# A change to a kernel

A Trainium2 kernel in raw Bass. Each change is traced through the code before it is run; then its result is given, and at the end why.

## The inputs

From the reference program:

~~~python
D_MODEL = 1024
BATCH = 1
SEQ = 1024
DEPTH = 1
DEC_BATCH = 1
DEC_SEQ = 512
PAST_LEN = 128
D_S5 = D_MODEL // 2
S5_GROUP = 16
S5_GROUPS = D_S5 // S5_GROUP
S5_STATE = 64
N_DIR = 2
D_CONV = D_MODEL // 2
CONV_WIDTH = 3
N_MEM = 256
XATTN_HEADS = 4
XATTN_HEAD_DIM = D_MODEL // XATTN_HEADS
D_FF = -(-8 * D_MODEL // (3 * 256)) * 256
N_GATES = 2
D_IN = D_S5 + 3 * D_CONV + N_GATES * D_MODEL
EPS = 1e-6
DT_MIN = 1e-3
DT_MAX = 1e-1
kernel_name = "hybrid_s5_shortconv_memxattn_encoder"
~~~

The reference program's inputs, by name, type and shape:

~~~text
x_prompt: float32 [1, 1024, 1024]
x_sample: float32 [1, 512, 1024]
mem_prompt: float32 [1, 256, 1024]
mem_sample: float32 [1, 256, 1024]
norm_mix_g: float32 [1, 1024]
w_in: float32 [1, 1024, 4096]
b_gate: float32 [1, 2048]
s5_a_re: float32 [1, 2, 32, 64]
s5_a_im: float32 [1, 2, 32, 64]
s5_log_dt: float32 [1, 2, 32]
s5_b_re: float32 [1, 2, 32, 64, 16]
s5_b_im: float32 [1, 2, 32, 64, 16]
s5_c_re: float32 [1, 2, 32, 16, 64]
s5_c_im: float32 [1, 2, 32, 16, 64]
s5_d: float32 [1, 512]
w_glu_a: float32 [1, 512, 1024]
w_glu_b: float32 [1, 512, 1024]
conv_w: float32 [1, 3, 512]
w_conv_out: float32 [1, 512, 1024]
w_o: float32 [1, 1024, 1024]
norm_xattn_g: float32 [1, 1024]
norm_mem_g: float32 [1, 1024]
w_q: float32 [1, 1024, 1024]
w_kv: float32 [1, 1024, 2048]
w_xo: float32 [1, 1024, 1024]
norm_ffn_g: float32 [1, 1024]
w_gate_up: float32 [1, 1024, 5632]
w_down: float32 [1, 2816, 1024]
norm_final_g: float32 [1024]
~~~

## The kernel

This version passes the check below. Parts that the changes do not touch are left out, as marked.

~~~python
import math
import concourse.bass as bass
from concourse import mybir
F32 = mybir.dt.float32
F32R = mybir.dt.float32r
I32 = mybir.dt.int32
ALU = mybir.AluOpType
ACT = mybir.ActivationFunctionType
AX = mybir.AxisListType
P = 128
D = 1024
KT = D // P
T_PROMPT, T_SAMPLE = 1024, 512
T = T_PROMPT + T_SAMPLE
BLK = 512
NB = T // BLK
# ... lines 17 to 25 left out
GROUPS, GP, NS = 32, 16, 64
GD = 2 * GROUPS
# ... lines 28 to 35 left out
RING = 6
STAGES = [("kv", 16, 1), ("u", 4, 3), ("conv", 12, 3), ("co", 4, 6), ("gate", 16, 3), ("glu", 8, 6),
          ("wo", 8, 3), ("q", 8, 3), ("xo", 16, 2)]
SLOT0, RES0 = {}, {}
_n = _q = 0
for _name, _slots, _per in STAGES:
    SLOT0[_name], RES0[_name] = _n, _q
    _n += _slots
    _q += _slots * _per
SLOT0["ffn"], RES0["ffn"] = _n, _q
CHUNKS = FT // 2
GRP, HB = T // 2, T // 4
RINGF, RAWS = 6, 3
G_STEPS = FT
G_ENTRIES, G_RAWS = 7 * FT + 4 * CHUNKS, 6 * CHUNKS
PAIR0 = 14
SIDE = 2
STAGE0 = SIDE
FFN_W = SLOT0["xo"] + KT
XO_SLOTS = 2 * KT
Y_SPLITS = (GROUPS // 4, 3 * GROUPS // 8, GROUPS // 2 - 1)
B11, T2, B21, T3, T1, T4, B22 = range(7)
STAGED = (T1, B11, T3, B22, T2, B21, T4)
OPIECES = (((0, 0, BLK, 0),), ((0, BLK, GRP, 0), (1, 0, 2 * BLK - GRP, GRP - BLK)), ((1, 2 * BLK - GRP, GRP, 0),))
PRODUCTS = ((0, B11), (1, T2), (0, B21), (1, T3), (2, T1), (3, T4), (2, B22))
LOG2E = 1.4426950408889634
LN2_HI, LN2_LO = 0.693359375, -2.12194440e-4
QUAD = 4
WROW = 20 * GP
SCAN_STEPS = NCP
ROUND = 12582912.0
TWO_PI = (6.28125, 0.0019350051879882812, 3.0199159819185e-07)
class Count:
    def __init__(self, sem):
        self.sem, self.n, self.raised = sem, 0, 0
    def up(self, ins, k=1):
        ins.then_inc(self.sem, k)
        self.n = self.n + k
        self.raised += k
        return self.n
    def enter(self, i, each):
        self.base, self.each, self.raised = self.n, each, 0
        self.n = self.base + i * each
    def leave(self, times):
        assert self.raised == self.each, (self.raised, self.each)
        self.n = self.base + times * self.each
def build(nc, io, scratch):
    base = 2048
    assert nc.sbuf_base <= base
# ... lines 85 to 105 left out
    s5d = keep("s5d", [GROUPS])
# ... lines 107 to 127 left out
    BX, BY, CX, CY, BBX, BBY = (at(n, 36 + 2 * i, [GROUPS, GP]) for i, n in
# ... lines 129 to 142 left out
    U = at("U", 49, [GROUPS, NC])
# ... lines 144 to 150 left out
    GS = at("GS", 77, [T])
    WO, ML = [at("WO0", 83, [QUAD, 2, P])], [at(f"ML{q}", 87 + 2 * q, [QUAD, P]) for q in range(2)]
    YHL = at("YHL", 0, [2, HT, T], F32R)
    YH1 = at("YH1", 73, [2, T], F32R)
    G1L, G2L = at("G1L", 48, [2, T]), at("G2L", 60, [2, T])
    COL = [at(f"COL{n}", kb, [T]) for n, kb in enumerate((0, 24))]
    SB = at("SB", 85, [T])
    HR = at("HR", 0, [KT, T])
    SQ2 = at("SQ2", 48, [2, T])
    ACC2 = at("ACC2", 82, [T])
    NT = at("NT", 88, [BLK])
    QS = at("QS", 66, [2, T])
    XR = at("XR", 66, [2, T])
    KL = at("KL", 48, [2, 2, M2])
    VL = at("VL", 56, [2, 2, 4, P])
    PB = at("PB", 64, [2, 4, NMEM])
    PT = at("PT", 72, [2, 2, BLK])
    QL = at("QL", 80, [2, 2, BLK])
# ... lines 169 to 175 stand in the diff
    XF = [low(f"XF{n}", 12 * n + 6, [HT, HB]) for n in range(7)]
    AF = low("AF", 84, [2, 2, GRP], F32R)
    RINGS = (96, 104, 112, 100, 108, 116)
    EH = [low(f"EH{n}", kb, [BLK], F32R) for n, kb in enumerate(RINGS)]
    EL = [low(f"EL{n}", kb + 2, [BLK], F32R) for n, kb in enumerate(RINGS)]
    SW = [at(f"SW{n}", 48 + 2 * n, [BLK]) for n in range(4)]
    UP1, UP2 = at("UP1", 56, [HB]), at("UP2", 57.5, [HB])
    RAW = [at(f"RAW{n}", 60 + 4 * n, [SLOTW]) for n in range(RAWS)]
    RAWX = at("RAWX", 88.5, [SLOTW])
    S1T, U2T, U3T, G2T, SG1, SG2 = (at(n, 72 + 1.5 * i, [HB]) for i, n in
                                    enumerate(("S1T", "U2T", "U3T", "G2T", "SG1", "SG2")))
    FA, FS = at("FA", 82, [GRP]), at("FS", 85, [GRP])
    FSQ = low("FSQ", 0, [2, KT, HB])
    FACC = low("FACC", 24, [2, HB])
    ON = [low(f"ON{g}", 48 * g, [2, KT, GRP], F32R) for g in range(2)]
    SQX = at("SQX", 72, [2, GRP])
    XT1, XT4, XB22 = (at(n, 75 + 6 * i, [HT, HB]) for i, n in enumerate(("XT1", "XT4", "XB22")))
    SF = [at(f"SF{n}", 81 + 1.5 * n, [HB]) for n in range(5)]
    SL = [at(f"SL{n}", 81 + 1.5 * n, [HB], F32R) for n in range(5)]
    SH = [at(f"SH{n}", 88.5 + 1.5 * n, [HB], F32R) for n in range(3)]
    XD = nc.dram_tensor("scratch_XD", (7, 2, P, HT, HB), F32).ap()
    U_d, CO_d, G_d, V_d, W_d, BB_d, L_d, M_d, Y_d, KV_d, Q_d = (
# ... lines 198 to 201 left out
    PS = [nc.alloc_psum_tensor(f"bank{i}", [P, BLK], F32) for i in range(8)]
    sem = {}
    def S(name):
        if name not in sem:
            sem[name] = nc.alloc_semaphore(name)
        return sem[name]
# ... lines 208 to 210 left out
    whi, wlo = S("weights_hi"), S("weights_lo")
    res, evac = S("results"), S("evacuated")
    def loop(eng, times):
        return eng.Fori(0, times)
# ... lines 215 to 220 left out
    def bank(q):
        return PS[(q - RES0["u"]) % RING]
# ... lines 223 to 227 left out
    def y_part(low, k):
        return YHL[:, low, k] if k > 1 else YH1[:, low] if k else XN[:, low, KT - 1]
# ... lines 230 to 247 left out
    def operand(kind, rg, ru):
        gate, up = raw_tile(rg), raw_tile(ru)
        return (gate[:, 0:BLK], SW[1][:], gate[:, BLK:], SW[2][:], SW[0][:], up[:, BLK:], SW[3][:])[kind]
    def down_operand(m, rd):
        return RAW[(rd + m // 2) % RAWS][:, m % 2 * BLK:(m % 2 + 1) * BLK]
    def one(a, i):
        return a[:, i] if isinstance(i, int) else a[:, bass.ds(i, 1)].rearrange(
            {3: "p o a -> p (o a)", 4: "p o a b -> p (o a) b"}[len(a.shape)])
    def tile_of(a, i):
        return a[i] if isinstance(i, int) else a[bass.ds(i, 1)].rearrange("o p t -> p (o t)")
    @block.sync
    def _(sp):
        def weights(n, parity, i=0):
            if not (isinstance(i, int) and n + 2 * i < 2):
                sp.wait_ge(wlo, n - 1 + 2 * i)
            sp.dma_start(WR[:, parity, :], tile_of(io["W_all"], n + 2 * i)).then_inc(raw[parity], 16)
        weights(0, 0)
        for k in range(0, KT, 2):
            sp.dma_start(MEM[:, k:k + 2, :], io["memT"][:, k:k + 2, :]).then_inc(S(f"mem_in{k // 2}"), 16)
        weights(1, 1)
        weights(2, 0)
# ... lines 269 to 276 left out
        weights(3, 1)
# ... lines 278 to 289 left out
        for n in range(2, 2 * KT):
            weights(n + 2, n % 2)
# ... lines 292 to 302 left out
        for j in range(4):
            weights(SLOT0["u"] + j + 2, j % 2)
            sp.wait_ge(evac, RES0["u"] + NB * (j + 1))
            sp.dma_start(U_d[j * P:(j + 1) * P], UB[:, j % 2]).then_inc(S(f"u_stored{j % 2}"), 16)
        with loop(nc.sync, 6) as i:
            for par in range(2):
                weights(SLOT0["conv"] + par + 2, par, i)
# ... lines 310 to 320 left out
        for j in range(4):
            weights(SLOT0["co"] + j + 2, j % 2)
# ... lines 323 to 349 left out
        for par in range(2):
            s5a_loads(par, par)
        for par in range(2):
            store_lags(par, par)
        with nc.sync.Fori(1, 7) as i:
            for par in range(2):
                s5a_loads(2 * i + par, par)
                store_lags(2 * i + par, par)
        for par in range(2):
            store_lags(14 + par, par)
        for par in range(2):
            sp.wait_ge(S(f"lags_stored{par}"), 8 * 16)
        for s in range(C):
            sp.dma_start(M_d[GP * s:GP * (s + 1)],
                         L_d[:, :, (C - 1 - s) * GP:(C - 1 - s) * GP + P]).then_inc(S("m_stored"), 16)
        def load_wo(q):
            sp.dma_start(WO[q][:].rearrange("p g d c -> p g (d c)"),
                         W_d[:, QUAD * q:QUAD * (q + 1), GP:GP + 2 * P]).then_inc(s5b_in(q), 16)
        def load_ml(q):
            sp.dma_start(ML[q][:], M_d[:, QUAD * q:QUAD * (q + 1), :]).then_inc(s5b_in(q), 16)
        sp.wait_ge(S("m_stored"), 128)
        sp.wait_ge(S("states_bwd"), 16)
# ... lines 372 to 387 stand in the diff
            k, half = q // 2, q % 2
            sp.wait_ge(S(f"y_stored{q % 4}"), 16 * (q // 4 + 1))
            for g in range(4 * half, 4 * half + 4):
                sp.dma_start(YL[GP * g:GP * (g + 1), k], y_rows[8 * k + g]).then_inc(S(f"y_in{k}"), 16)
        for q in range(GROUPS // QUAD):
            load_y(q)
        def glu_loads(j):
            b = j % 2
            if j >= 2:
                sp.wait_ge(S("merged_lo"), NB * (j - 1))
            for dst, src in ((COL[b][:], CO_d[j]), (G2L[:, b], G_d[KT + j]), (G1L[:, b], G_d[j])):
                sp.dma_start(dst, src).then_inc(S(f"glu_in{b}"), 16)
        glu_loads(0)
        for j in range(KT):
            weights(SLOT0["glu"] + j + 2, j % 2)
            if j + 1 < KT:
                glu_loads(j + 1)
        sp.wait_ge(S("merged_lo"), NB * KT)
        for k in range(2):
            sp.dma_start(XR[:, k, :], io["xT"][k]).then_inc(S(f"xr_in{k}"), 16)
        def wo(i, more_x):
            for par in range(2):
                weights(SLOT0["wo"] + par + 2, par, i)
                if more_x:
                    sp.wait_ge(evac, RES0["wo"] + NB * (par + 1) + 2 * NB * i)
                    sp.dma_start(XR[:, par, :], tile_of(io["xT"], 2 * i + par + 2)).then_inc(S(f"xr_in{par}"), 16)
        with loop(nc.sync, 3) as i:
            wo(i, True)
        wo(3, False)
        def queries(i):
            for par in range(2):
                weights(SLOT0["q"] + par + 2, par, i)
                sp.wait_ge(evac, RES0["q"] + NB * (par + 1) + 2 * NB * i)
                sp.dma_start(tile_of(Q_d, 2 * i + par), QS[:, par, :]).then_inc(S(f"q_stored{par}"), 16)
# ... lines 422 to 431 left out
        for par in range(2):
# ... lines 433 to 441 left out
        for par in range(2):
# ... lines 443 to 450 left out
        def xo_weights(j):
            sp.wait_ge(wlo, SLOT0["xo"] + j - 1)
            sp.dma_start(WR[:, j % 2, :], io["W_all"][SLOT0["xo"] + j % KT]).then_inc(raw[j % 2], 16)
        def raw_load(r, slot, used):
            if used is not None:
                sp.wait_ge(S("entry_lo"), used)
# ... lines 457 to 505 left out
    def _(pool):
# ... lines 507 to 515 left out
        for par in range(2):
# ... lines 517 to 531 left out
        for out, src, n, sign, down in ((PVR, PR, C, 1.0, 0), (PVI, PI, C, plus, 0),
                                        (PWR, PR, NPOW, minus, 1), (PWI, PI, NPOW, -1.0, 1)):
            for d in range(2):
                a = src[:, 0:n, d * GROUPS:(d + 1) * GROUPS]
                then(nc.gpsimd.tensor_scalar(out[:, 0:n, d * GROUPS:(d + 1) * GROUPS],
# ... lines 537 to 540 left out
        for d in range(2):
# ... lines 542 to 548 left out
            cr, ci = (a[:, d * GROUPS:(d + 1) * GROUPS].unsqueeze(2).to_broadcast([P, GROUPS, GP])
                      for a in (CR, CIS))
            bt = TX[:, 0:GROUPS * GP].rearrange("p (g q) -> p g q", q=GP)
# ... lines 552 to 561 left out
            with loop(nc.gpsimd, 4) as i:
                step.enter(i, 8)
                for par in range(2):
                    g0 = 8 * i + 4 * par
                    made = 16 * d + 4 * i + 2 * par
                    def powers(a, n):
                        a = a[:, 0:n, bass.ds(d * GROUPS + g0, 4)]
# ... lines 569 to 592 left out
        with loop(nc.gpsimd, 4) as i:
# ... lines 594 to 604 left out
    def _(pe):
        def product(out, w, x, first, last, onto=False):
            pe_mm = nc.tensor.matmul
            pe_mm(out, w[1], x[0], start=first, stop=False, skip_group_check=onto)
            pe_mm(out, w[0], x[1], start=False, stop=False, skip_group_check=onto)
            return pe_mm(out, w[0], x[0], start=False, stop=last, skip_group_check=onto)
        def wts(par, c):
            return WHI[:, par, c * P:(c + 1) * P], WLO[:, par, c * P:(c + 1) * P]
        def xin(k, b):
            return XN[:, 0, k, blk(b)], XN[:, 1, k, blk(b)]
        def dense(q, i, each, par, tiles, ins):
            for r, (cols, b) in enumerate((t, b) for t in tiles for b in range(NB)):
                pe.wait_ge(evac, q + r - RING + 1 + each * i)
                for k, c in enumerate(cols):
                    last = product(bank(q + r)[:], wts(par, c), ins(k, b), k == 0, k == len(cols) - 1)
                last.then_inc(res, 1)
        def last_pair(name, norm):
            q = RES0[name] + NB * (KT - 2)
            pe.wait_ge(wlo, SLOT0[name] + KT - 1)
            dense(q, 0, 0, 0, K8, xin)
            q += NB
            pe.wait_ge(wlo, SLOT0[name] + KT)
            for k in range(KT):
                for b in range(NB):
                    if k == 0:
                        pe.wait_ge(evac, q + b - RING + 1)
                    last = product(bank(q + b)[:], wts(1, k), xin(k, b), k == 0, k == KT - 1)
                    if k == KT - 1:
                        last.then_inc(res, 1)
                if k < KT - 1:
                    last.then_inc(S("xn_free"), 1)
        def slots(name, times, tiles, ins, first=0):
            per = NB * len(tiles)
            with nc.tensor.Fori(first, times) as i:
                for par in range(2):
                    pe.wait_ge(wlo, SLOT0[name] + par + 1 + 2 * i)
                    dense(RES0[name] + per * par, i, 2 * per, par, tiles, ins)
        K8 = [list(range(KT))]
        K4 = [list(range(HT)), list(range(HT, 2 * HT))]
        def first_pair(name, ready, norm=None):
            q = RES0[name]
            pe.wait_ge(wlo, SLOT0[name] + 1)
            pe.wait_ge(evac, q - 4 if name == "u" else q + NB - RING)
            for k in range(KT):
                pe.wait_ge(*ready(k))
                for b in range(NB):
                    last = product(bank(q + b)[:], wts(0, k), xin(k, b), k == 0, k == KT - 1)
                    if k == KT - 1:
                        last.then_inc(res, 1)
            if norm is not None:
                sums(norm, ACC2, range(2))
            pe.wait_ge(wlo, SLOT0[name] + 2)
            q += NB
            for b in range(NB):
                pe.wait_ge(evac, q + b - RING + 1)
                for k in range(KT):
                    last = product(bank(q + b)[:], wts(1, k), xin(k, b), k == 0, k == KT - 1)
                last.then_inc(res, 1)
                if norm is not None and b == 0:
                    sums(norm, ACC2, range(2, NB))
        def first_half_pair(name, ready, ins):
            q = RES0[name]
            pe.wait_ge(wlo, SLOT0[name] + 1)
            pe.wait_ge(evac, q)
            for k in range(HT):
                if k < HT - 1:
                    pe.wait_ge(*ready(k, NB - 1 if name == "co" else 0))
                for n in range(2 * NB):
                    if k == HT - 1 and n < NB:
                        pe.wait_ge(*ready(k, n))
                    if k == 0 and name == "glu" and n == 4:
                        pe.wait_ge(S("y_made"), GROUPS // 2)
                    last = product(bank(q + n)[:], wts(0, n // NB * HT + k), ins(k, n % NB), k == 0, k == HT - 1)
                    if k == HT - 1:
                        last.then_inc(res, 1)
            pe.wait_ge(wlo, SLOT0[name] + 2)
            dense(q + 2 * NB, 0, 0, 1, K4, ins)
        def sums(norm, acc, blocks=range(NB)):
# ... lines 683 to 691 left out
        def key(n):
            pe.wait_ge(wlo, n + 1)
            if n >= 4:
                pe.wait_ge(evac, n - 3)
            for k in range(KT):
                if n == 0:
                    pe.wait_ge(S("mem_lo"), k + 1)
                last = product(key_bank(n)[:], wts(n % 2, k), (MN[:, 0, k, :], MN[:, 1, k, :]), k == 0, k == KT - 1)
            last.then_inc(res, 1)
        def value(half, j):
            par = j % 2
            pe.wait_ge(wlo, KT + 4 * half + j + 1)
            for m in range(M2 // P):
# ... lines 705 to 707 left out
                for kk in range(2):
                    k, cols = 2 * j + kk, slice(kk * BLK, (kk + 1) * BLK)
                    last = product(PS[4 * half + m][:], (MN[:, 0, k, rows], MN[:, 1, k, rows]),
                                   (WHI[:, par, cols], WLO[:, par, cols]), k == 0, k == KT - 1)
            last.then_inc(res, 1)
# ... lines 713 to 735 left out
        slots("u", 2, K8, xin, first=1)
        slots("conv", 6, K8, xin)
        cin = lambda k, b: (CIN[:, k, 0, blk(b)], CIN[:, k, 1, blk(b)])
        first_half_pair("co", lambda k, b: (S("cin_lo"), NB * k + 1 + b), cin)
        slots("co", 2, K4, cin, first=1)
        pe.wait_ge(evac, RES0["gate"] - 5)
        def s5a(i):
            for par in range(2):
# ... lines 744 to 748 left out
                if not isinstance(i, int):
# ... lines 750 to 761 left out
                if not isinstance(i, int):
                    pe.wait_ge(S("h_fwd"), 4 * (it - 1))
                    pe.wait_ge(S("h_bwd"), 4 * (it - 1))
                elif par == 0:
                    pe.wait_ge(S("u_in"), 128)
                    pe.wait_ge(evac, RES0["gate"])
                for g in range(2):
                    u = one(U, 2 * it + g)
                    last = nc.tensor.matmul(PS[2 + par][:, g * NC:(g + 1) * NC], VT[:, par, 2 * g * P:(2 * g + 1) * P],
                                            u, start=True, stop=True)
                last.then_inc(S("states_fwd"), 1)
                for g in range(2):
                    u = one(U, 2 * it + g)
                    out = PS[4 + par][:, g * NC:(g + 1) * NC]
                    w = VT[:, par, (2 * g + 1) * P:(2 * g + 2) * P]
                    last = nc.tensor.matmul(out, w, u, start=True, stop=True)
                last.then_inc(S("states_bwd"), 1)
        s5a(0)
        with nc.tensor.Fori(1, 8) as i:
            s5a(i)
        pe.wait_ge(S("v_staged"), 16)
        pe.wait_ge(S("h_fwd"), 60)
        pe.wait_ge(wlo, SLOT0["gate"] + 1)
        dense(RES0["gate"], 0, 0, 0, K8, xin)
        pe.wait_ge(S("h_fwd"), 64)
# ... lines 787 to 793 stand in the diff
            for g in range(QUAD):
                it = 2 * q + g // 2
                if g % 2 == 0 and it == 2:
                    pe.wait_ge(evac, RES0["glu"])
                if g % 2 == 0 and it >= 4:
                    pe.wait_ge(S("y_made"), it - 3)
                out = PS[4 + (it + 2) % 4][:, g % 2 * NC:(g % 2 + 1) * NC]
                nc.tensor.matmul(out, ML[q][:, g, :], U[:, QUAD * q + g, :], start=True, stop=False)
                for d in (1, 0):
                    for c0, n, slot in ((0, NCP, 0), (NCP, NCS, SLOT_S)):
                        o = out[:, c0:c0 + n]
                        h = H[:, slot // 2:(slot + n) // 2, d * GROUPS + QUAD * q + g, :]
                        last = nc.tensor.matmul((o[:, ::-1] if d else o).rearrange("p (s t) -> p s t", t=2),
                                                WO[q][:, g, d, :], h, start=False, stop=d == 0 and c0 > 0)
                if g % 2:
                    last.then_inc(S("s5_out"), 1)
        yin = lambda k, b: (y_part(0, k)[:, blk(b)], y_part(1, k)[:, blk(b)])
        pe.wait_ge(S("y_made"), GROUPS // 2 - 2)
        first_half_pair("glu", lambda k, b: (S("y_lo"), k + 1 + b), yin)
        slots("glu", 4, K4, yin, first=1)
        first_pair("wo", lambda k: (S("merged_lo"), NB * (k + 1)))
        slots("wo", 3, K8, xin, first=1)
        last_pair("wo", 1)
        first_pair("q", lambda k: (S("hn_lo"), k + 1), 1)
        slots("q", 4, K8, xin, first=1)
# ... lines 819 to 856 left out
        def xo_part(j, b, ks):
            g = j // KT
            for k in ks:
                last = product(xo_bank(j, b), wts(j % 2, k), (ON[g][:, 0, k, acol(b)], ON[g][:, 1, k, acol(b)]),
                               k == 0, k == KT - 1)
            if k == KT - 1:
                last.then_inc(res, 1)
# ... lines 864 to 868 left out
        for n in range(HEADS * NB):
# ... lines 870 to 872 left out
            else:
                if n == HEADS * NB - 2:
                    pe.wait_ge(wlo, SLOT0["xo"] + 1)
# ... lines 876 to 883 left out
        for j in range(1, XO_SLOTS):
# ... lines 885 to 890 left out
            pe.wait_ge(wlo, SLOT0["xo"] + j + 1)
# ... lines 892 to 900 left out
        def ffn_step(n, p, s, g, first=False, side=False):
            for j, (bk, op) in enumerate(PRODUCTS):
# ... lines 903 to 906 left out
                pe.wait_ge(S("entry_lo"), n + j + 1)
                if first and g:
                    pe.wait_ge(S(f"xop_in{op}"), 32)
                if first and g == 0:
                    pe.wait_ge(S("x_ready"), j + 1)
                if j == 0 and not (first and g == 0):
                    pe.wait_ge(S("silu"), 2 * s - 1)
                if j == 1 and not (first and g == 0):
# ... lines 915 to 919 left out
                if j == 4 and not (first and g == 0):
                    pe.wait_ge(S("summed"), 5 * s)
                if j == 4 and first and g:
# ... lines 923 to 926 left out
                for a in range(HT):
                    last = product(PS[bk][:, 0:HB], factors((p + j) % RINGF, a), (XH[op][:, a, :], XL[op][:, a, :]),
                                   fresh and a == 0, a == HT - 1, not fresh)
                last.then_inc(S("products"), 1)
        def down(n, p, d):
            for m in range(4):
                pe.wait_ge(S("entry_lo"), n + m + 1)
                for k in range(2):
                    if m == 0:
                        pe.wait_ge(S("act_lo"), 4 * d + 2 * k + 2)
                    for r in range(4):
                        used = 4 * m + r - 3
                        if k == 0 and not (isinstance(d, int) and 16 * d + used <= 0):
                            pe.wait_ge(S("down_added"), 16 * d + used)
                        last = product(PS[4 + r][:, 0:HB], factors((p + m) % RINGF, 2 * (r // 2) + k),
# ... lines 942 to 944 left out
        def last_down(n, p, d):
            for b in range(2):
                for m in range(4):
                    pe.wait_ge(S("entry_lo"), n + m + 1)
                    for e in range(2):
# ... lines 950 to 952 left out
                        elif idx < RING:
                            pe.wait_ge(S("summed"), 5 * G_STEPS * (d // CHUNKS + 1))
                        else:
                            pe.wait_ge(S("down_added"), 16 * d + idx - RING + 1)
                        for k in range(2):
                            pe.wait_ge(S("act_lo"), 4 * d + 2 * k + b + 1)
                            last = product(PS[2 + (idx + 2) % RING][:, 0:HB], factors((p + m) % RINGF, 2 * e + k),
# ... lines 960 to 972 left out
        for g in range(2):
            n, s, d = G_ENTRIES * g, G_STEPS * g, CHUNKS * g
            ffn_step(n, 0, s, g, first=True)
# ... lines 976 to 989 left out
    def _(act):
        def copy(out, in_, scale=1.0):
            return nc.scalar.activation(out, in_, ACT.Copy, scale=scale)
        def hi(m, q, i=0, each=0, di=1):
            par = m % 2
            act.wait_ge(raw[par], 16 * (m // 2 + 1) + 16 * di * i)
            act.wait_ge(res, q + each * i)
# ... lines 997 to 999 left out
        def root(out, in_):
            return nc.scalar.activation(out, in_, ACT.Abs_reciprocal_sqrt, scale=1.0 / D, bias=epsc[:, 0:1])
# ... lines 1002 to 1052 left out
        with loop(nc.scalar, 2) as i:
# ... lines 1054 to 1073 left out
        with loop(nc.scalar, 2) as i:
            for par in range(2):
                hi_pair("co", i, 6, par)
        def states_away(it, src, d, signal):
            src = src[:, 0:2 * NC].rearrange("p (g c) -> p g c", g=2)
            for slot, n, c in ((0, NCP, 0), (SLOT_S, NCS, NCP)):
                for odd in range(2):
                    dst = states_of(d * GROUPS + 2 * it, slot, n, odd)
                    copy(dst, src[:, :, c + odd:c + n:2]).then_inc(signal, 1)
        def s5a(i):
            for par in range(2):
                it = 2 * i + par
                act.wait_ge(S("v_turned"), it + 1)
                if not isinstance(i, int):
# ... lines 1088 to 1096 left out
        def gate(i):
            for par in range(2):
                hi_pair("gate", i, NB, par)
                act.wait_ge(S("gate_stored"), 32 * i + 16 * par)
                copy(bcol[:, par:par + 1], bgate[:, bass.ds(2 * i + par, 1)]).then_inc(S("bias"), 1)
                act.wait_ge(S("bias"), 2 * i + par + 1)
                for b in range(NB):
                    n = NB * par + b
                    act.wait_ge(evac, RES0["gate"] + n + 1 + 2 * NB * i)
                    nc.scalar.activation(GS[:, blk(b)], TG[:, n % 2, :], ACT.Sigmoid, bias=bcol[:, par:par + 1]
                                         ).then_inc(S("gate_made"), 1)
        for par in range(2):
            act.wait_ge(S(f"lags_stored{par}"), 128)
        with loop(nc.scalar, 8) as i:
            gate(i)
        def y_split(k):
            act.wait_ge(S(f"y_in{k}"), 128)
            if k == 1:
                act.wait_ge(S("gate_stored"), 16 * 2 * KT)
            copy(y_part(0, k).rearrange("p (c t) -> p c t", t=C), YL[:, k].rearrange("p t c -> p c t")
                 ).then_inc(S("y_hi"), 1)
        for it in range(GROUPS // 2):
# ... lines 1119 to 1121 left out
            if it % 2:
                act.wait_ge(S("y_made"), it + 1)
                g = slice(QUAD * (it // 2), QUAD * (it // 2 + 1))
# ... lines 1125 to 1130 left out
        def glu(i):
            for par in range(2):
                j = 2 * i + par
                hi_pair("glu", i, 6, par)
                for b in range(NB):
                    act.wait_ge(evac, RES0["glu"] + 6 * par + b + 1 + 12 * i)
                    nc.scalar.activation(SB[:, blk(b)], SB[:, blk(b)], ACT.Sigmoid).then_inc(S("glu_gate"), 1)
                if isinstance(i, int) and par:
                    act.wait_ge(res, RES0["glu"] + 6 * KT)
# ... lines 1140 to 1143 left out
        with loop(nc.scalar, 3) as i:
            glu(i)
        glu(3)
        def residual(name, norm):
            def pair(i):
                for par in range(2):
                    j = 2 * i + par
                    hi_pair(name, i, NB, par)
                    act.wait_ge(evac, RES0[name] + NB * (par + 1) + 2 * NB * i)
                    if not isinstance(i, int):
                        act.wait_ge(S("squares_added"), KT * (norm - 1) + j - 1)
                        apart()
                    nc.scalar.activation(SQ2[:, par, :], one(HR, j), ACT.Square).then_inc(S("squares"), 1)
            pair(0)
            with nc.scalar.Fori(1, 3) as i:
                pair(i)
            hi_pair(name, 3, NB, 0)
            square(norm, KT - 2, RES0[name] + NB * (KT - 1), SQ2[:, 0, :])
            if norm == 1:
                hi_pair(name, 3, NB, 1)
        def square(norm, k, made, out):
            act.wait_ge(evac, made)
            if k >= 2:
                act.wait_ge(S("squares_added"), KT * (norm - 1) + k - 1)
            nc.scalar.activation(out, HR[:, k, :], ACT.Square).then_inc(S("squares"), 1)
        def split_residual(name, norm):
# ... lines 1170 to 1176 stand in the diff
                copy(XN[:, 0, k, :], HR[:, k, :], gain[:, k:k + 1]).then_inc(S("hn_hi"), 1)
            square(norm, KT - 1, RES0[name] + NB * KT, SQ2[:, 1, :])
            nxt = "q" if norm == 1 else "ffn"
            hi(SLOT0[nxt] + 1, RES0[nxt])
            roots(norm)
        residual("wo", 1)
        split_residual("wo", 1)
        hi_pair("q", 0, NB, 1)
        with nc.scalar.Fori(1, 4) as i:
            for par in range(2):
                hi_pair("q", i, NB, par)
        nc.scalar.activation(rcol[:, 0:1], epsc[:], ACT.Exp)
        act.wait_ge(S("q_stored0"), 64)
        def softmax(n):
            par = n % 2
            for lt in range(4):
                if lt % 2 == 0:
                    act.wait_ge(S("maxima"), 2 * n + lt // 2 + 1)
# ... lines 1195 to 1232 left out
        def ffn_step(n, p, s, odd, rg, ru, follow, rd, ng, nu, i, fresh=False, side=None, roots=None, close=False):
            for j in range(7):
                if close and j == 6:
# ... lines 1236 to 1239 left out
                if j == 0:
                    if not (isinstance(s, int) and s == 0):
# ... lines 1242 to 1252 left out
                elif follow == "S":
                    next_hi(j - 1, n + 6 + j, q, s + 1, ng, nu, i)
                elif j < 5:
                    down_hi(j - 1, n + 6 + j, q, rd, i)
                elif ng is not None:
                    next_hi(j - 5, n + 6 + j, q, s + 1, ng, nu, i)
# ... lines 1259 to 1264 left out
                if j == 6:
                    act.wait_ge(S("summed"), 5 * s + 5)
                    if not (isinstance(s, int) and s == 0):
                        act.wait_ge(S("acts"), 2 * s)
                    nc.scalar.activation(SG2[:], G2T[:], ACT.Silu).then_inc(S("silu"), 1)
        def down(n, p, s, d, ng, nu, i, side=None, stage=None):
            for m in range(4):
                act.wait_ge(S("down_made"), 16 * d + 4 * m + 4)
                next_hi(2 + m, n + 6 + m, (p + 6 + m) % RINGF, s, ng, nu, i)
                if side and m in (0, 2):
                    side_square(side[0], side[1] + m // 2)
                if stage is not None:
# ... lines 1277 to 1315 left out
        for j in range(XO_SLOTS):
# ... lines 1317 to 1329 left out
            if j == 14:
                x_hi(2)
                x_hi(3)
                act.wait_ge(wlo, SLOT0["xo"] + XO_SLOTS - 1)
                next_hi(0, 0, 0, 0, 0, 1, 0)
            if j == 15:
                act.wait_ge(res, RES0["ffn"] - 2)
                next_hi(1, 1, 1, 0, 0, 1, 0)
                next_hi(2, 2, 2, 0, 0, 1, 0)
                act.wait_ge(wlo, SLOT0["xo"] + XO_SLOTS)
                next_hi(3, 3, 3, 0, 0, 1, 0)
        act.wait_ge(res, RES0["ffn"])
# ... lines 1342 to 1344 left out
        for g in range(2):
# ... lines 1346 to 1348 left out
            def pair(i, last=False):
                q = r + 4 + 6 * i
                ffn_step(n + PAIR0 + 18 * i, 2, s + 2 + 2 * i, 0, q, q + 1, "D", q + 2, q + 4, q + 5, 0,
# ... lines 1352 to 1357 left out
                else:
                    ffn_step(n + PAIR0 + 11 + 18 * i, 1, s + 3 + 2 * i, 1, q + 4, q + 5, "D", q + 6,
                             q + 8 if g == 0 else None, q + 9, 0, close=True)
# ... lines 1361 to 1379 left out
    def _(dve):
# ... lines 1381 to 1387 left out
        def ts(out, a, s1, s2, op0, op1=None):
            then(V.tensor_scalar(out, a, s1, s2, op0, op1) if op1 is not None
                 else V.tensor_scalar(out, a, s1, None, op0))
        def lo(m, di_i=0):
            par = m % 2
            dve.wait_ge(whi, m + 1 + di_i)
            V.tensor_tensor(WLO[:, par, :], WR[:, par, :], WHI[:, par, :].bitcast(F32), ALU.subtract
                            ).then_inc(wlo, 1)
        def rest(out, full, part):
            return V.tensor_tensor(out, full, part.bitcast(F32), ALU.subtract)
        def newton(r, total, scratch):
            t = scratch[:, 0:r.shape[-1]]
            tt(t, r, r, ALU.mult)
            then(V.scalar_tensor_tensor(out=t, in0=total, scalar=D * EPS, in1=t, op0=ALU.add, op1=ALU.mult))
            ts(t, t, -0.5 / D, 1.5, ALU.mult, ALU.add)
# ... lines 1403 to 1472 left out
        def key_out(n):
            dve.wait_ge(res, n + 1)
# ... lines 1475 to 1477 left out
        def values_out(half):
            for m in range(M2 // P):
                n = KT + 4 * half + m
                dve.wait_ge(res, KT + 4 * (half + 1))
                if half:
                    dve.wait_ge(S(f"kv_stored{n % 2}"), 16 * (KT // 2 + 2))
                V.tensor_scalar(VVS[:, m, :], PS[4 * half + m][:], rcol[:, m:m + 1], None, ALU.mult).then_inc(evac, 1)
# ... lines 1485 to 1497 left out
        for k in range(KT):
            dve.wait_ge(S("mem_hi"), k + 1)
            V.scalar_tensor_tensor(out=MN[:, 1, k, :], in0=MEM[:, k, :], scalar=gains[:, 1, k:k + 1],
                                   in1=MN[:, 0, k, :].bitcast(F32), op0=ALU.mult, op1=ALU.subtract
                                   ).then_inc(S("mem_lo"), 1)
        lo(1)
        for k in range(4):
            mem_sum(k)
        lo(2)
        for k in range(4, KT):
            mem_sum(k)
        lo(3)
        dve.wait_ge(S("mem_root"), 1)
        newton(RM[:], PS[6][:], NT0).then_inc(S("mem_rms"), 1)
        dve.wait_ge(S("mem_rms"), 1)
        dve.wait_ge(S("mem_root"), 2)
        newton(rcol[:], PS[7][:, 0:4], NT0).then_inc(S("mem_rms"), 1)
        dve.wait_ge(S("mem_rms"), 2)
# ... lines 1516 to 1521 stand in the diff
            if n in X_SLOT:
                x_tile(X_SLOT[n])
            if n == 6:
                parameters(0)
# ... lines 1526 to 1533 stand in the diff
            if n == 2 * KT - 1:
                parameters(5)
                parameters(6)
            if n == KT + 6:
                for b in range(NB):
                    dve.wait_ge(S("root"), b + 1)
                    newton(RB[:, blk(b)], PS[b][:], NT0).then_inc(S("rms"), 1)
                    dve.wait_ge(S("rms"), b + 1)
        values_out(1)
        def take(q, i=0, each=0):
            dve.wait_ge(res, q + 1 + each * i)
            return bank(q)[:]
        for par in range(2):
            dve.wait_ge(S(f"kv_stored{par}"), 128)
        for j in range(4):
            lo(SLOT0["u"] + j + 1)
            if j >= 2:
                dve.wait_ge(S(f"u_stored{j % 2}"), 16)
# ... lines 1552 to 1556 left out
        for par in range(2):
# ... lines 1558 to 1561 left out
        with loop(V, 2) as i:
# ... lines 1563 to 1616 left out
        for par in range(2):
            dve.wait_ge(S(f"tables_stored{par}"), 2 * 4 * 32)
        with loop(V, 2) as i:
# ... lines 1620 to 1624 left out
        def s5a(i):
            for par in range(2):
# ... lines 1627 to 1640 left out
                for slot, n, c in ((0, NCP, 0), (SLOT_S, NCS, NCP)):
                    for odd in range(2):
                        dst = states_of(GROUPS + 2 * it, slot, n, odd)
                        V.tensor_copy(dst, src[:, :, c:c + n][:, :, ::-1][:, :, odd::2]).then_inc(S("h_bwd"), 1)
        with loop(V, 8) as i:
# ... lines 1646 to 1669 left out
        def gates(i, both, pair, steps):
            for par in range(2):
                lo(SLOT0["gate"] + par + 1, 2 * i)
                for b in range(NB):
                    n = NB * par + b
                    src = take(RES0["gate"] + n, i, 2 * NB)
                    if both != "first" or n >= 2:
                        dve.wait_ge(S("gate_made"), n - 1 + 2 * NB * i)
                    V.tensor_tensor(TG[:, n % 2, :], src, RB[:, blk(b)], ALU.mult).then_inc(evac, 1)
                for s in range(steps[par]):
                    advance(pair, steps[0] * par + s, both is not False)
        gates(0, "first", 0, (8, 8))
# ... lines 1682 to 1701 left out
        def glu(i):
            for par in range(2):
                j = 2 * i + par
                q = RES0["glu"] + 6 * par
                lo(SLOT0["glu"] + par + 1, 2 * i)
# ... lines 1707 to 1728 left out
        with loop(V, 3) as i:
            step.enter(i, 2 * NB)
            glu(i)
            step.leave(3)
        glu(3)
# ... lines 1734 to 1737 left out
        def residual(name, norm, first):
            def pair(i):
                for par in range(2):
                    j = 2 * i + par
                    lo(SLOT0[name] + par + 1, 2 * i)
                    if first:
                        dve.wait_ge(S(f"xr_in{par}"), 16 * (i + 1))
                    for b in range(NB):
                        src = take(RES0[name] + NB * par + b, i, 2 * NB)
                        h = one(HR, j)[:, blk(b)]
                        V.tensor_tensor(h, src, XR[:, par, blk(b)] if first else h, ALU.add).then_inc(evac, 1)
                    if par or not isinstance(i, int):
# ... lines 1750 to 1754 left out
            def last(j):
                for b in range(NB):
                    src = take(RES0[name] + NB * j + b)
                    if first and b == 0:
                        dve.wait_ge(S(f"xr_in{j % 2}"), 16 * (j // 2 + 1))
                    h = HR[:, j, blk(b)]
                    V.tensor_tensor(h, src, XR[:, j % 2, blk(b)] if first else h, ALU.add).then_inc(evac, 1)
# ... lines 1762 to 1830 left out
        def entry_lo(n, p, src):
            dve.wait_ge(S("entry_hi"), n + 1)
            V.tensor_tensor(EL[p][:], src, EH[p][:].bitcast(F32), ALU.subtract).then_inc(S("entry_lo"), 1)
        def combine_two(s, rg, ru, i):
            gate, up = raw_tile(rg), raw_tile(ru)
            dve.wait_ge(S(f"raw{ru % RAWS}"), raw_count(ru, i))
            V.tensor_tensor(SW[0][:], up[:, 0:BLK], up[:, BLK:], ALU.add).then_inc(S("combined"), 1)
            dve.wait_ge(S(f"raw{rg % RAWS}"), raw_count(rg, i))
            dve.wait_ge(S("combined"), 4 * s + 1)
            V.tensor_tensor(SW[1][:], SW[0][:], gate[:, 0:BLK], ALU.subtract).then_inc(S("combined"), 1)
        def combine_rest(s, rg, ru):
            gate, up = raw_tile(rg), raw_tile(ru)
            V.tensor_tensor(SW[2][:], gate[:, 0:BLK], up[:, 0:BLK], ALU.subtract).then_inc(S("combined"), 1)
            dve.wait_ge(S("combined"), 4 * s + 2)
            V.tensor_tensor(SW[3][:], gate[:, BLK:], SW[1][:], ALU.subtract).then_inc(S("combined"), 1)
        def next_lo(kind, n, p, s, rg, ru, i):
            entry_lo(n, p, operand(kind, rg, ru))
# ... lines 1848 to 1851 left out
        def gated(s, b):
            dve.wait_ge(S("silu"), 2 * s + b + 1)
            dve.wait_ge(S("summed"), 5 * s + (4, 3)[b])
            up, gate = (UP1, UP2)[b], (SG1, SG2)[b]
            V.tensor_tensor(up[:], up[:], gate[:], ALU.mult).then_inc(S("acts"), 1)
# ... lines 1857 to 1859 left out
        def ffn_step(n, p, s, odd, rg, ru, follow, rd, ng, nu, i, fresh=False, side=None, recip=None, at=None,
                     close=False):
            for j in range(7):
# ... lines 1863 to 1866 left out
                if j == 2 and not fresh:
                    gated(s - 1, 1)
                    gated_lo(s - 1, 1 - odd, 0)
                if j == 3:
                    if s == 0:
                        dve.wait_ge(S("x_ready"), 5)
                    with_first(U3T, 1, S1T, (S("first_kept"), s + 1), j, s)
                    if not fresh:
                        gated_lo(s - 1, 1 - odd, 1)
                if j == 4:
                    if s:
                        dve.wait_ge(S("act_lo"), 2 * s)
                    with_first(UP2, 2, U3T, (S("summed"), 5 * s + 2), j, s)
                if j == 5:
                    with_first(UP1, 3, U3T, (S("summed"), 5 * s + 2), j, s)
                    if close:
                        gated(s, 0)
                if j == 6:
# ... lines 1885 to 1894 stand in the diff
                    next_lo(6, n + 6, q, s, rg, ru, i)
                elif follow == "S":
                    next_lo(j - 1, n + 6 + j, q, s + 1, ng, nu, i)
                elif j < 5:
# ... lines 1899 to 1912 stand in the diff
                    side_add(side[0], side[1] + j // 6)
                if recip and j == at:
                    t, b = recip
                    reciprocal(t, b, gcol(2 - t, b), sums_bank(b), FS)
        def down_add(d, g, m):
            for r in range(4):
                dve.wait_ge(S("down_made"), 16 * d + 4 * m + r + 1)
                h = HR[:, 2 * m + r // 2, gcol(g, r % 2)]
                V.tensor_tensor(h, PS[4 + r][:, 0:HB], h, ALU.add).then_inc(S("down_added"), 1)
        def last_add(d, b, k):
            dve.wait_ge(S("down_made"), 16 * d + 8 * b + k + 1)
            h = HR[:, k, gcol(d // CHUNKS, b)]
            V.tensor_tensor(h, PS[2 + (8 * b + k + 2) % RING][:, 0:HB], h, ALU.add).then_inc(S("down_added"), 1)
        def down(n, p, s, d, g, ng, nu, i, side=None, stage=None, y=None):
            for m in range(4):
                down_add(d, g, m)
                if y is not None and m == 1:
                    h = HR[:, y, 0:GRP]
# ... lines 1931 to 1936 stand in the diff
                    stage_part(stage // 2, 4 * (stage % 2) + m)
        def tile_normed(out, k, c):
            return V.scalar_tensor_tensor(out=out, in0=HR[:, k, c], scalar=gains[:, 3, k:k + 1], in1=RB[:, c],
                                          op0=ALU.mult, op1=ALU.mult)
        def normed(out, half, b):
            for a in range(HT):
                last = tile_normed(out[:, a, :], half * HT + a, gcol(0, b))
            last.then_inc(S("x_made"), 1)
        def mixed(out, one_, other, op):
            V.tensor_tensor(out[:], one_[:], other[:], op).then_inc(S("x_made"), 1)
        def x_lo(j):
            dve.wait_ge(S("x_high"), j + 1)
            rest(XL[j][:], (XF[0], XF[1], XF[2], XF[3], XT1, XT4, XB22)[j][:], XH[j][:]).then_inc(S("x_ready"), 1)
        def side_add(g, k):
            dve.wait_ge(S("side_squares"), KT * g + k + 1)
            if k:
                dve.wait_ge(S("side_added"), KT * g + k)
                V.tensor_tensor(FA[:], FA[:], FS[:], ALU.add).then_inc(S("side_added"), 1)
# ... lines 1955 to 2011 left out
        for j in range(XO_SLOTS):
# ... lines 2013 to 2044 left out
            if j == 15:
                x_lo(3)
                combine_two(0, 0, 1, 0)
                combine_rest(0, 0, 1)
                entry_lo(1, 1, operand(1, 0, 1))
                entry_lo(2, 2, operand(2, 0, 1))
                entry_lo(3, 3, operand(3, 0, 1))
            for b in range(2):
                dve.wait_ge(res, RES0["xo"] + 2 * j + b + 1)
# ... lines 2054 to 2056 left out
        entry_lo(4, 4, operand(4, 0, 1))
        entry_lo(5, 5, operand(5, 0, 1))
        for g in range(2):
# ... lines 2060 to 2062 left out
            def pair(i, last=False):
                q = r + 4 + 6 * i
                ffn_step(n + PAIR0 + 18 * i, 2, s + 2 + 2 * i, 0, q, q + 1, "D", q + 2, q + 4, q + 5, 0,
# ... lines 2066 to 2072 left out
                else:
                    ffn_step(n + PAIR0 + 11 + 18 * i, 1, s + 3 + 2 * i, 1, q + 4, q + 5, "D", q + 6,
                             q + 8 if g == 0 else None, q + 9, 0, close=True)
# ... lines 2076 to 2112 left out
def kernel(**inputs):
# ... lines 2114 to 2121 left out
    values = a["w_kv"][0][:, D:].reshape(4, 2, P, 2, BLK).transpose(3, 0, 2, 1, 4).reshape(KT, P, SLOTW)
    kv = np.concatenate([tiles(a["w_kv"][0][:, :D]), values])
# ... lines 2124 to 2126 left out
    glu = np.concatenate([tiles(a["w_glu_b"][0]), tiles(a["w_glu_a"][0])], 2)
# ... lines 2128 to 2132 left out
    stream = np.concatenate([kv, u, conv, co, g, glu, tiles(a["w_o"][0]), tiles(a["w_q"][0]),
# ... lines 2134 to 2145 left out
    arrays = {
# ... lines 2147 to 2156 left out
        "s5_d": a["s5_d"][0].reshape(GROUPS, GP).T,
# ... lines 2158 to 2167 left out
    shapes = {"U": (DH, C, NC), "CO": (KT, P, T), "G": (2 * KT, P, T), "V": (P, GROUPS, 2, P),
              "W": (P, GROUPS, WROW), "BB": (2, P, GROUPS, GP), "L": (GP, GROUPS, LAGS * GP),
              "M": (P, GROUPS, P), "Y": (P, GROUPS, NC), "KV": (2 * KT, P, M2), "Q": (KT, P, T)}
# ... lines 2171 to 2173 left out
    y = np.asarray(r.results[0]["yT"]).reshape(D, T).T
    return y[None, :T_PROMPT], y[None, T_PROMPT:]
~~~

## The check

Each version is built for the chip and then run in the instruction-level simulator with its race detector on. The run must end, and the outputs must be finite and agree with the reference within bounds. A version can fail by a data race, a semaphore race, a deadlock, NaN or inf, wrong values, a read of memory that it has not written, or a refusal by the build. The simulator fills memory that was never written with NaN and refuses most reads of bytes that still belong to an earlier tile.

## Change 1, to the kernel above

~~~diff
--- before.py
+++ after.py
@@ -169,7 +169,7 @@
     def low(name, kb, shape, dt=F32):
         return nc.alloc_sbuf_tensor_at(name, [P] + shape, dt, offset=base + int(kb * K))
     YL = low("YL", 0, [HT, C, NC])
-    WO += [low(f"WO{q}", 42 + 6 * q, [QUAD, 2, P]) for q in range(1, GROUPS // QUAD)]
+    WO += [low(f"WO{q}", 42 + 6 * q if q > 1 else 24, [QUAD, 2, P]) for q in range(1, GROUPS // QUAD)]
     ML += [low(f"ML{q}", 46 + 6 * q, [QUAD, P]) for q in range(2, GROUPS // QUAD)]
     XH = [low(f"XH{n}", 12 * n, [HT, HB], F32R) for n in range(7)]
     XL = [low(f"XL{n}", 12 * n + 6, [HT, HB], F32R) for n in range(7)]
@@ -372,16 +372,21 @@
         load_wo(0)
         for q in range(2):
             load_ml(q)
-        with loop(nc.sync, 8) as i:
+        def gate(i, par):
+            weights(SLOT0["gate"] + par + 2, par, i)
+            if isinstance(i, int) and par:
+                sp.wait_ge(S("xn_free"), 1)
+                for q in range(1, GROUPS // QUAD):
+                    load_wo(q)
+                    if q > 1:
+                        load_ml(q)
+            sp.wait_ge(S("gate_made"), 2 * NB * i + NB * (par + 1))
+            sp.dma_start(tile_of(G_d, 2 * i + par), GS[:]).then_inc(S("gate_stored"), 16)
+        with loop(nc.sync, 7) as i:
             for par in range(2):
-                weights(SLOT0["gate"] + par + 2, par, i)
-                sp.wait_ge(S("gate_made"), 2 * NB * i + NB * (par + 1))
-                sp.dma_start(tile_of(G_d, 2 * i + par), GS[:]).then_inc(S("gate_stored"), 16)
-        sp.wait_ge(res, RES0["glu"])
-        for q in range(1, GROUPS // QUAD):
-            load_wo(q)
-            if q > 1:
-                load_ml(q)
+                gate(i, par)
+        for par in range(2):
+            gate(7, par)
         sp.wait_ge(S("gate_stored"), 16 * 2 * KT)
         y_rows = Y_d.rearrange("(t p) g c -> g p t c", p=GP)
         def load_y(q):
@@ -787,7 +792,19 @@
         pe.wait_ge(S("h_bwd"), 64)
         pe.wait_ge(wlo, SLOT0["gate"] + 2)
         dense(RES0["gate"] + NB, 0, 0, 1, K8, xin)
-        slots("gate", 8, K8, xin, first=1)
+        slots("gate", 7, K8, xin, first=1)
+        pe.wait_ge(wlo, SLOT0["gate"] + 2 * KT - 1)
+        dense(RES0["gate"] + NB * (2 * KT - 2), 0, 0, 0, K8, xin)
+        pe.wait_ge(wlo, SLOT0["gate"] + 2 * KT)
+        for k in range(KT):
+            for b in range(NB):
+                if k == 0:
+                    pe.wait_ge(evac, RES0["glu"] - NB + b - RING + 1)
+                last = product(bank(RES0["glu"] - NB + b)[:], wts(1, k), xin(k, b), k == 0, k == KT - 1)
+                if k == KT - 1:
+                    last.then_inc(res, 1)
+            if k == KT - 3:
+                last.then_inc(S("xn_free"), 1)
         pe.wait_ge(S("scan"), SCAN_STEPS * 5)
         for q in range(GROUPS // QUAD):
             pe.wait_ge(s5b_in(q), 64 if q > 1 else 32)
@@ -1170,7 +1187,7 @@
             gain = gains[:, norm + 1, :]
             for k in range(KT):
                 if k < KT - 1:
-                    act.wait_ge(S("xn_free"), (KT - 1) * (norm - 1) + k + 1)
+                    act.wait_ge(S("xn_free"), (KT - 1) * (norm - 1) + k + 2)
                 else:
                     act.wait_ge(res, RES0[name] + NB * KT)
                     act.wait_ge(evac, RES0[name] + NB * KT)
@@ -1516,6 +1533,8 @@
         key_out(0)
         key_out(1)
         for n in range(3, 2 * KT):
+            if n == KT + 4:
+                values_out(0)
             lo(n + 1)
             if n <= KT:
                 key_out(n - 1)
@@ -1526,8 +1545,6 @@
                 parameters(1)
             if n == KT + 3:
                 parameters(2)
-            if n == KT + 4:
-                values_out(0)
             if n == KT + 5:
                 parameters(3)
                 parameters(4)
@@ -1885,10 +1902,12 @@
                     with_first(G2T, 2, U2T, (S("summed"), 5 * s + 1), j, s)
                 if s == 0 and j == 1:
                     x_lo(T4)
-                if s == 0 and j == 4:
+                if s == 0 and j == 2:
                     x_lo(B22)
                 q = (p + 6 + j) % RINGF
                 if follow == "S" and j == 1:
+                    if s == 0:
+                        combine_two(s + 1, ng, nu, i)
                     dve.wait_ge(S("entry_lo"), n + 7)
                     combine_rest(s + 1, ng, nu)
                 if j == 0:
@@ -1899,14 +1918,14 @@
                     entry_lo(n + 6 + j, q, down_operand(j - 1, rd))
                 elif ng is not None:
                     next_lo(j - 5, n + 6 + j, q, s + 1, ng, nu, i)
-                if follow == "S" and j == 0:
+                if follow == "S" and j == 0 and s:
                     dve.wait_ge(S("entry_lo"), n + 5)
                     combine_two(s + 1, ng, nu, i)
                 if close and j == 5:
                     gated_lo(s, odd, 0)
                 if follow == "D" and ng is not None and j == 5:
                     combine_two(s + 1, ng, nu, i)
-                if follow == "D" and ng is not None and j == 6:
+                if follow == "D" and ng is not None and j == 6 and close:
                     dve.wait_ge(S("entry_lo"), n + 7)
                     combine_rest(s + 1, ng, nu)
                 if side and j in (4, 6):
@@ -1931,6 +1950,8 @@
                     V.scalar_tensor_tensor(out=h, in0=h, scalar=gains[:, 4, y:y + 1], in1=RB[:, 0:GRP],
                                            op0=ALU.mult, op1=ALU.mult).then_inc(S("y_first"), 1)
                 next_lo(2 + m, n + 6 + m, (p + 6 + m) % RINGF, s, ng, nu, i)
+                if m == 0:
+                    combine_rest(s, ng, nu)
                 if side and m in (1, 3):
                     side_add(side[0], side[1] + m // 2)
                 if stage is not None:
~~~

### Trace

1. Hunks in order.
   - `WO[1]` moves from low 48 KB to low 24 KB; WO2 to WO7 and ML2 to ML7 stay.
   - SP: the `res >= RES0["glu"]` wait is dropped. The WO/ML loads move into `gate(7, 1)` behind `xn_free >= 1`.
   - PE: the gate loop shrinks to 6 trips. The last two gate slots are unrolled, the last one k-outer over three banks, with an `xn_free` increment at `k == KT - 3`.
   - ACT: the `xn_free` thresholds rise by one.
   - DVE startup: `values_out(0)` precedes `lo(13)`.
   - DVE ffn: `x_lo(B22)` moves from j=4 to j=2, and `combine_two` for s=0 moves to j=1. `combine_rest` is kept at j=6 only under `close`.
   - DVE down: `combine_rest` is added after m=0's `next_lo`.

2. Sizes. NC is T/C = 192, so YL is 4·8·192·4 = 24576 bytes, low 0 to 24 KB. WO is 4·2·128·4 = 4 KB and ML is 4·128·4 = 2 KB. WO1 now covers 24 to 28 KB and starts exactly where YL ends. WO7 is 84 to 88 KB and ML7 is 46+42 = 88 to 90 KB. No overlap exists among the new tiles.

3. Where is XN? Its allocation is among the omitted lines. Its indexing `XN[:, 0, k, blk(b)]` and `XN[:, 1, k, blk(b)]` gives [2, 8, 1536] of 4 bytes, 6 KB per k and 96 KB in all. The low region agrees: ON0 and ON1 are 48 KB each at 0 and 48, and the rings begin at 96. The glu parts kept in `XN[:, low, KT - 1]` would be 42 to 48 and 90 to 96, exactly the strips that YL, WO and ML avoid. The passing code loads these tiles only after every gate product (`res >= RES0["glu"]`), which also fits an overlap with XN. So XN at low 0 is strongly indicated: XN[:,0,k] at 6k and XN[:,1,k] at 48+6k.

4. Map tiles to k. WO1 (24 to 28) is in XN[:,0,4]. WO2/ML2 (54 to 60) fill XN[:,1,1]; WO3/ML3 fill XN[:,1,2]; WO5/ML5 (72 to 78) fill XN[:,1,4]; WO6/ML6 (78 to 84) fill XN[:,1,5]. WO7/ML7 (84 to 90) fill XN[:,1,6]. The last of these must wait for k=6 to be read.

5. PE's last gate slot. At k=0, b=0..2 it waits for evac and starts three banks. At k=5, after b=2, `last.then_inc(S("xn_free"), 1)` fires. The Trainium skill's TensorE page states that matmuls start and complete in program order, so this increment covers reads of k=0..5. It does not cover k=6, whose nine matmuls follow. Each `product` there reads `XN[:, 1, 6, blk(b)]` as x[1].

6. SP's trip `gate(7, 1)`. `weights(SLOT0["gate"] + 3, 1, 7)` waits `wlo >= gate + 2 + 14`, i.e. gate+16. PE waits for that same count before it starts the last slot, so it orders nothing at the end of it. Then `sp.wait_ge(S("xn_free"), 1)` passes after k=5. The loop issues WO1, WO2, ML2, ..., WO7, ML7 with no other wait. The `gate_made` wait stands after the loads.

7. Does an earlier dependency hold WO7 back? `load_wo` reads W_d and writes `WO[q]` only; `load_ml` likewise. Being twelfth and thirteenth in SP's issue order gives delay, not order, against PE's k=6. PE signals `res` only at k=7, and no wait on it stands before the DMA. The write of 84 to 90 KB and PE's reads of XN[:,1,6] are unordered. The question stays open against this code: it is a write-after-read race.

8. k=7 is safe, since strips 42 to 48 and 90 to 96 are not loaded. WO1 in XN[:,0,4] was read at k=4, before the signal. YL loads wait on `y_stored`, which follows S5 products issued after all the gates on PE, so 0 to 24 KB is closed.

9. Gate counts. `slots("gate", 7, ..., first=1)` covers slots 2 to 13. Slot 14 uses wlo gate+15 and results gate+42..44; slot 15 uses gate+16 and results glu−3..glu−1. Evac thresholds glu−3+b−6+1 match `dense`. SP makes 7 trips of two plus two unrolled, 16 stores. No deadlock arises here.

10. `xn_free`. One gate increment plus k+1 in `last_pair` gives k+2 when XN[k] is free. At k=6 the threshold is 8 and seven increments plus one supply it. All increments come from PE in order. This closes.

11. `values_out(0)` at n=12 waits `res >= 12`. PE's value(0,3) needs wlo 8+0+3+1 = 12; `lo(12)` at n=11 already makes it 13. No cycle.

12. FFN. In `down`, m=0 handles kind 2, which reads raw gate; kinds 3 and 6 read SW[2] and SW[3]. Placing `combine_rest` after m=0 precedes kind 3 at m=1. Non-closing D steps drop it once and `down` restores it once, so `combined` keeps four per step. Prior reads of SW[2]/SW[3] lie before `down_made`, since PE's down waits on later `entry_lo` counts.

13. For s=0, `combine_two` at j=1 lost its direct `entry_lo >= n+5` wait. SW[0] was read by `entry_lo(4, ...)`, with `entry_lo(5, ...)` and j=0's kind 6 behind it on the same queue. ACT's read is covered, as `entry_lo` waits on `entry_hi`. Whether a wait retained in lines 1863 to 1866 covers DVE's own read is not visible. `x_lo(B22)` at j=2 needs x_high 7; ACT's place for it is omitted too. Neither is counted as a fault.

14. Weighing. The k=5 signal frees XN through strip 5, while the loads behind it reach strip 6. This fault is met at the end of the gates, before the FFN, and is unordered on every schedule; timing may hide it from the values but not from a race detector. The remaining doubt is the omitted XN address, which steps 3 and 8 support. The forecast is a data race between SP's WO7/ML7 DMA and PE's reads of XN[:, 1, 6].

Verdict before the run: it fails with a data race (chance of passing: 10 in 100).

### Result

The version failed with a data race.

~~~text
RaceCondition: Single-core race (core 0)
WRITE(WO7_145) without proper synchronization with prior op READ(XN_49) which is PE instruction #3224, but this WRITE is only synchronized with PE instructions through #3222. The current op is SDMA packets on HWDGE queue of SP (qSPDynamicHW) engines 0,1,2,3,4,5,6,7,8,9,10,11,12,13,14,15 (#213 on engine 0).
Prior Instruction I-3581 :  PE Matmult out=[dt.float32@bank3_set:[[512, 128], [1, 512]]] in=[dt.float32r@XN_49_set+21504:[[24576, 128], [1, 512]], dt.float32r@WHI_51_set+1792:[[2048, 128], [1, 128]]] start_tensor_calc=False stop_tensor_calc=False tile_size=(128, 128) tile_position=(0, 0) 
Current Instruction I-581 :  SP DMACopy out=[dt.float32@WO7_145_set:[[1024, 128], [256, 4], [1, 256]]] in=[dt.float32@scratch_W_set+8976:[[10240, 128], [320, 4], [1, 256]]] queue=qSPDynamicHW mode=Copy oob_is_err=True cce_op=AluOpType.bypass single_packet=False ant_dge_precooked=True  update:S[s5b_in4]+=16
~~~

## Trying a fix

Steps 5 to 7 found it: XN_49+21504 is 14·1536, so XN[:, 1, 6, block 0], and WHI_51+1792 is slot 1, k=6. PE #3222 is thus the k=5 signal and #3224 the uncovered read. The `xn_free` increment must follow k=6.

~~~diff
--- before.py
+++ after.py
@@ -804,5 +804,5 @@
                 if k == KT - 1:
                     last.then_inc(res, 1)
-            if k == KT - 3:
+            if k == KT - 2:
                 last.then_inc(S("xn_free"), 1)
         pe.wait_ge(S("scan"), SCAN_STEPS * 5)
~~~

At k=6 the increment follows every read of strips 0 to 6, and WO and ML touch nothing of strip 7. It stays a single increment, apart from the `res` ones at k=7, so ACT's raised thresholds still fit. No wait is added, and PE has no wait between k=5 and k=6, so no cycle. What remains is a fault hidden behind this one, above all the s=0 `combine_two` at j=1 without its `entry_lo` wait, whose cover rests on left-out lines. Chance of passing: 88 in 100.

The patched version failed with a data race.

~~~text
RaceCondition: Single-core race (core 0)
WRITE(SW0_186) without proper synchronization with prior op READ(SW0_186) which is DVE instruction #1582, but this WRITE is only synchronized with DVE instructions through #1577.
Prior Instruction I-19211 : DVE TensorTensor wait:S[entry_hi]>=5 out=[dt.float32r@EL4_184_set:[[512, 128], [1, 512]]] in=[dt.float32@SW0_186_set:[[512, 128], [1, 512]], dt.float32@EH4_178_set:[[512, 128], [1, 512]]] op=AluOpType.subtract  update:S[entry_lo]++1
Current Instruction I-19222 : DVE TensorTensor wait:S[raw0]>=32 out=[dt.float32@SW0_186_set:[[512, 128], [1, 512]]] in=[dt.float32@RAW0_192_set:[[1024, 128], [1, 512]], dt.float32@RAW0_192_set+512:[[1024, 128], [1, 512]]] op=AluOpType.add  update:S[combined]++1
~~~

### A second try, on top of the first

The first cause and patch were right: that race is gone, and one it hid shows. DVE #1582 is `entry_lo(4, 4, ...)`, kind 4, reading SW0 into EL4. The write, waiting on raw0, is `combine_two` of step 1 at s=0, j=1. DVE is ordered only through #1577, so that read is not covered. The change put this call before `dve.wait_ge(S("entry_lo"), n + 7)` and left out the old `n + 5` wait. The existing wait must precede it: kind 6 at j=0 already brings the count to n+7. In `down`, `combine_rest` likewise reads the gate tile after kind 2's increment, the tile's last entry. A reload waiting on that count, likely in left-out lines, would not cover it, so the call goes before `next_lo`.

~~~diff
--- before.py
+++ after.py
@@ -1907,7 +1907,7 @@
                 q = (p + 6 + j) % RINGF
                 if follow == "S" and j == 1:
+                    dve.wait_ge(S("entry_lo"), n + 7)
                     if s == 0:
                         combine_two(s + 1, ng, nu, i)
-                    dve.wait_ge(S("entry_lo"), n + 7)
                     combine_rest(s + 1, ng, nu)
                 if j == 0:
@@ -1950,7 +1950,7 @@
                     V.scalar_tensor_tensor(out=h, in0=h, scalar=gains[:, 4, y:y + 1], in1=RB[:, 0:GRP],
                                            op0=ALU.mult, op1=ALU.mult).then_inc(S("y_first"), 1)
-                next_lo(2 + m, n + 6 + m, (p + 6 + m) % RINGF, s, ng, nu, i)
                 if m == 0:
                     combine_rest(s, ng, nu)
+                next_lo(2 + m, n + 6 + m, (p + 6 + m) % RINGF, s, ng, nu, i)
                 if side and m in (1, 3):
                     side_add(side[0], side[1] + m // 2)
~~~

Count n+7 includes the SW0 read at n+5, so the write is ordered. The count is already issued by DVE itself, so no cycle. In `down`, `down_add` for m=0 waits on `down_made`, which follows PE's `entry_lo` wait past kind 6, so SW[2] and SW[3] are free before kind 2; `combined` keeps four per step. The open risk is `x_lo(B22)` at j=2, whose ACT side stands in left-out lines. Chance of passing: 76 in 100.

The patched version passed the check.

The patched version passed; it was not run on a chip. The run confirms both cures: `xn_free` at k=6 and the `entry_lo` wait before `combine_two`. The first gives up the loads' overlap with k=6; the second waits to n+7 where n+5 would do. Moving `combine_rest` ahead of `next_lo` in `down` rests on a guess at left-out reload waits; no run tested it alone, so its need is unproven.

## Why change 1 failed

The deciding rule is the message's: a write needs proper synchronization, here a wait, that covers an engine's earlier compute reads of its bytes. In the kernel before the change, `sp.wait_ge(res, RES0["glu"])` protected `WO1` to `WO7` and `ML2` to `ML7`. The Trainium skill's page "Trainium Architecture — The Big Picture" calls unsynchronised concurrent access to the same memory a real hazard, so a chip is exposed to the first fault too. WO7 is the twelfth load issued, which may hide the damage; not run.

The second fault falls under the same rule within one engine: the check takes DVE's program order as no order between its read of SW0 and its later write. Before the change, `dve.wait_ge(S("entry_lo"), n + 5)` stood in front of `combine_two` at s=0 as well. The run does not show whether a chip would meet this second race: `entry_lo(5, ...)` and kind 6 of j=0 stand between the read and the write on DVE's in-order queue.

The trace in hindsight. Steps 5 to 7 decided the first fault. Step 3 inferred XN's address from its printed uses, as its allocation is left out; the message supports it with a 24576-element row (96 KB) and the reported overlap with WO7. Its "exactly the strips" is too strong, since YL, WO and ML also leave 28 to 42 and 48 to 54 KB free, and step 4 leaves out WO4 and ML4 (66 to 72 KB, XN[:,1,3]); neither changes the verdict. Step 8's `y_stored` link also rests on left-out lines.

Step 13 named the `entry_lo` wait missing before `combine_two` at s=0 but did not count it as a fault. The second run shows that it was one: no wait kept in the left-out lines covered DVE's own read. The other doubt of that step, `x_lo(B22)` at j=2, is closed by the pass of the patched version, which keeps it there.

Step 12 checked `combine_rest` in `down` against SW[2] and SW[3] but not against the life of the gate tile that it reads. The last patch moved the call, so no run shows whether the old place would have raced.

To carry over. When loads into reused memory are released by an earlier signal taken inside a k-outer matmul loop, map every destination to the k strip it covers and check that the signal follows the last read of the highest such strip. When a call moves across a wait, check that the wait it lost did not also order it after the engine's own earlier accesses that conflict with it.
